# Softmax with relative bias: partitions re-split over batch and head, three seven-row buffers, and a peeled tail of unequal groups

A Trainium2 kernel in Tile, reviewed for correctness before it was run.

## The reference

~~~python
import numpy as np
def setup_inputs():
    B, H, S = (2, 8, 2112)
    max_rel = 16
    return {'logits': np.random.randn(B, H, S, S).astype(np.float32), 'rel_bias': np.random.randn(H, 2 * max_rel + 1).astype(np.float32)}
def reference(logits, rel_bias):
    B, H, S, _ = logits.shape
    max_rel = 16
    pos = np.arange(S)
    rel = pos[:, None] - pos[None, :]
    rel_clipped = np.clip(rel, -max_rel, max_rel) + max_rel
    bias = rel_bias[:, rel_clipped].copy()
    logits = logits + bias[None, :, :, :]
    logits = logits - logits.max(axis=-1, keepdims=True)
    exp = np.exp(logits)
    return (exp / exp.sum(axis=-1, keepdims=True)).astype(np.float32)
import numpy as _np_drawn
_drawn = setup_inputs
def setup_inputs():
    _np_drawn.random.seed(92544728)
    return _drawn()
~~~

## The kernel before

This version passed the check below.

~~~python
from contextlib import ExitStack
import concourse.bass as bass
import concourse.tile as tile
from concourse import bass_utils, mybir
from concourse._compat import with_exitstack
FP32 = mybir.dt.float32
I32 = mybir.dt.int32
ACTF = mybir.ActivationFunctionType
ALU = mybir.AluOpType
ENG = mybir.EngineType
@with_exitstack
def kernel_body(
    ctx: ExitStack,
    tc: tile.TileContext,
    logits: bass.AP,
    rel_bias: bass.AP,
    out: bass.AP,
):
    nc = tc.nc
    P = 128
    B, H, S, S2 = logits.shape
    assert S == S2
    MR = 16
    W = 2 * MR + 1
    RP = H * S // P
    NB = S // RP
    assert NB * RP == S and RP * P == H * S and P // NB == H
    FW = S + RP - 1
    BIG = 3.0e38
    NBUF = 4
    R = 6
    M = NBUF // B
    G = M * R
    K = RP // G
    assert K * G == RP
    SW = S + G - 1
    DV = 4
    io = ctx.enter_context(tc.tile_pool(name="io", bufs=1))
    X = [io.tile([P, R * S], FP32, tag=f"X{b}", name=f"X{b}") for b in range(NBUF)]
    F2 = io.tile([P, SW + 1], FP32, tag="F2", name="F2")
    pid = io.tile([P, 2], I32, tag="pid", name="pid")
    own = io.tile([P, W + 2 * NB + 1], FP32, tag="own", name="own")
    rbK, rest, reg = own[:, 0:W], own[:, W : W + NB], own[:, W + NB : W + 2 * NB + 1]
    nmax = io.tile([P, NBUF * R], FP32, tag="nmax", name="nmax")
    tot = io.tile([P, NBUF * R], FP32, tag="tot", name="tot")
    rec = io.tile([P, NBUF * R], FP32, tag="rec", name="rec")
    num = rec[:, 0 : NB + 1]
    ps = ctx.enter_context(tc.tile_pool(name="ps", bufs=1, space=bass.MemoryType.PSUM))
    F = ps.tile([P, 2560], FP32, tag="F", name="F")
    Z = ps.tile([P, 512], FP32, tag="Z", name="Z")
    zc = [0]
    def small(n):
        zc[0] += 16 * -(-n // 16)
        return Z[:, zc[0] - 16 * -(-n // 16) : zc[0] - 16 * -(-n // 16) + n]
    eq, lt = (small(NB) for _ in range(2))
    hsel = small(H)
    le, gt = (small(NB + 1) for _ in range(2))
    qh = small(2)
    def view(t, offset, dims):
        return bass.AP(tensor=t.tensor, offset=t.offset + offset, ap=[[list(t.ap[0])[0], P]] + dims)
    def rows(t, k, m):
        return bass.AP(
            tensor=t.tensor, offset=t.offset + (m // M) * (H * S * S) + (m % M) * R * S + k * (G * S), ap=[[RP * S, P], [1, R * S]],
        )
    with tc.tile_critical(no_gpsimd_drain=True):
        ld = [nc.alloc_semaphore(f"ld{b}") for b in range(NBUF)]
        st = [nc.alloc_semaphore(f"st{b}") for b in range(NBUF)]
        added = nc.alloc_semaphore("added")
        expd = nc.alloc_semaphore("expd")
        scaled = nc.alloc_semaphore("scaled")
        inv = nc.alloc_semaphore("inv")
        inv2 = nc.alloc_semaphore("inv2")
        rb = nc.alloc_semaphore("rb")
        zero = nc.alloc_semaphore("zero")
        idx = nc.alloc_semaphore("idx")
        dve = nc.alloc_semaphore("dve")
        def take(eng, sem, n):
            eng.wait_ge(sem, n).then_inc(sem, -n)
        def load(k, m):
            nc.sync.dma_start(out=X[m][:, :], in_=rows(logits, k, m)).then_inc(ld[m], 16)
        def store(k, m):
            take(nc.scalar, scaled, R)
            nc.scalar.dma_start(out=rows(out, k, m), in_=X[m][:, :]).then_inc(st[m], 16)
        for m in range(NBUF):
            load(0, m)
        with nc.Fori(0, K - 1, 1, engines=[ENG.SP]) as k:
            for m in range(NBUF):
                take(nc.sync, st[m], 16)
                load(k + 1, m)
        for m in range(NBUF):
            take(nc.sync, st[m], 16)
        v = nc.vector
        done = [0]
        def then(ins):
            done[0] += 1
            ins.then_inc(dve, 1)
        def settle():
            take(v, dve, done[0])
            done[0] = 0
        Q = 32
        step = list(F2.ap[0])[0]
        T = F2[:, 0 : H * W]
        v.memset(T, 0.0).then_inc(zero, 1)
        nc.scalar.wait_ge(zero, 1)
        nc.scalar.dma_start(
            out=bass.AP(tensor=F2.tensor, offset=F2.offset, ap=[[Q * step, P // Q], [1, H * W]]),
            in_=bass.AP(tensor=rel_bias.tensor, offset=rel_bias.offset, ap=[[0, P // Q], [1, H * W]]),
        ).then_inc(rb, 16)
        nc.gpsimd.iota(pid[:, :], pattern=[[0, 2]], base=0, channel_multiplier=1).then_inc(idx, 1)
        nc.gpsimd.iota(
            num, pattern=[[1, NB + 1]], base=0, channel_multiplier=0,
            allow_small_or_imprecise_dtypes=True,
        ).then_inc(idx, 1)
        v.wait_ge(idx, 2)
        then(v.tensor_scalar(out=pid[:, 0:1], in0=pid[:, 0:1], scalar1=NB - 1, scalar2=None, op0=ALU.bitwise_and))
        then(v.tensor_scalar(out=pid[:, 1:2], in0=pid[:, 1:2], scalar1=4, scalar2=H - 1,
                             op0=ALU.logical_shift_right, op1=ALU.bitwise_and))
        settle()
        then(v.tensor_copy(out=qh, in_=pid[:, :]))
        settle()
        q, h = qh[:, 0:1], qh[:, 1:2]
        for o, n, s, op in ((eq, NB, q, ALU.is_equal), (lt, NB, q, ALU.is_lt), (hsel, H, h, ALU.is_equal),
                            (le, NB + 1, q, ALU.is_le), (gt, NB + 1, q, ALU.is_gt)):
            then(v.tensor_scalar(out=o, in0=num[:, 0:n], scalar1=s, scalar2=None, op0=op))
        v.wait_ge(rb, 16)
        then(v.stream_shuffle(out=T, in_=T, mask=[0] * Q))
        settle()
        heads = view(F2, H * W, [[W, H], [1, W]])
        then(v.tensor_tensor(out=heads, in0=view(F2, 0, [[W, H], [1, W]]), in1=view(hsel, 0, [[1, H], [0, W]]),
                             op=ALU.mult))
        settle()
        then(v.tensor_reduce(out=rbK, in_=view(F2, H * W, [[1, W], [W, H]]), axis=mybir.AxisListType.X, op=ALU.add))
        settle()
        low, high = rbK[:, W - 1 : W], rbK[:, 0:1]
        C0 = RP - 1 - MR
        bands = view(F, C0, [[RP, NB], [1, W]])
        then(v.tensor_scalar(out=rest, in0=lt, scalar1=low, scalar2=None, op0=ALU.mult))
        then(v.tensor_scalar(out=reg, in0=le, scalar1=low, scalar2=None, op0=ALU.mult))
        settle()
        then(v.scalar_tensor_tensor(out=rest, in0=gt[:, 0:NB], scalar=high, in1=rest, op0=ALU.mult, op1=ALU.add))
        then(v.scalar_tensor_tensor(out=reg, in0=gt, scalar=high, in1=reg, op0=ALU.mult, op1=ALU.add))
        then(v.tensor_tensor(out=bands, in0=view(eq, 0, [[1, NB], [0, W]]), in1=view(rbK, W - 1, [[0, NB], [-1, W]]),
                             op=ALU.mult))
        settle()
        then(v.tensor_tensor(out=bands, in0=bands, in1=view(rest, 0, [[1, NB], [0, W]]), op=ALU.add))
        then(v.tensor_copy(out=view(F, C0 + W, [[RP, NB - 1], [1, RP - W]]),
                           in_=view(reg, 1, [[1, NB - 1], [0, RP - W]])))
        then(v.tensor_copy(out=F[:, 0:C0], in_=reg[:, 0:1].to_broadcast([P, C0])))
        last = C0 + W + (NB - 1) * RP
        then(v.tensor_copy(out=F[:, last:FW], in_=reg[:, NB : NB + 1].to_broadcast([P, FW - last])))
        settle()
        def window(k):
            then(v.tensor_copy(out=F2[:, 0:SW], in_=F[:, bass.ds(RP - G - k * G, SW)]))
            settle()
        def row(m, i):
            return X[m][:, i * S : (i + 1) * S]
        def col(t, m, i, n=1):
            c = m * R + i
            return t[:, c : c + n]
        def add(m):
            take(v, ld[m], 16)
            for i in range(R):
                x = G - 1 - (m % M) * R - i
                v.tensor_tensor_reduce(
                    out=row(m, i), in0=row(m, i), in1=F2[:, x : x + S],
                    scale=-1.0, scalar=BIG, op0=ALU.add, op1=ALU.min, accum_out=col(nmax, m, i),
                ).then_inc(added, 1)
        def exps(m):
            for i in range(R):
                if i < R - 1:
                    nc.scalar.wait_ge(added, i + 1)
                else:
                    take(nc.scalar, added, R)
                nc.scalar.activation(
                    out=row(m, i), in_=row(m, i), func=ACTF.Exp, scale=-1.0, bias=col(nmax, m, i),
                    accum_out=col(tot, m, i),
                ).then_inc(expd, 1)
        def scale_one(m, i):
            v.tensor_scalar_mul(out=row(m, i), in0=row(m, i), scalar1=col(rec, m, i)).then_inc(scaled, 1)
        def scale(m):
            v.wait_ge(expd, DV)
            v.reciprocal(out=col(rec, m, 0, DV), in_=col(tot, m, 0, DV)).then_inc(inv, 1)
            take(v, inv, 1)
            for i in range(DV // 2):
                scale_one(m, i)
            take(v, expd, R)
            v.reciprocal(out=col(rec, m, DV, R - DV), in_=col(tot, m, DV, R - DV)).then_inc(inv2, 1)
            for i in range(DV // 2, DV):
                scale_one(m, i)
        def scale_rest(m):
            take(nc.scalar, inv2, 1)
            for i in range(DV, R):
                nc.scalar.activation(
                    out=row(m, i), in_=row(m, i), func=ACTF.Copy, scale=col(rec, m, i),
                ).then_inc(scaled, 1)
        with nc.Fori(0, K, 1, engines=[ENG.DVE]) as k:
            window(k)
            for m in range(NBUF):
                add(m)
                scale(m)
        with nc.Fori(0, K, 1, engines=[ENG.Activation]) as k:
            for m in range(NBUF):
                exps(m)
                scale_rest(m)
                store(k, m)
_INS = ['logits', 'rel_bias']
_OUTS = [((2, 8, 2112, 2112), 'float32')]
def kernel(**inputs):
    import numpy as _np
    import concourse.bacc as _bacc
    import concourse.tile as _tile
    from concourse import mybir as _mybir
    from concourse.bass_utils import run_bass_kernel_spmd as _run
    nc = _bacc.Bacc("TRN2", target_bir_lowering=False, num_devices=1)
    arrays, args = {}, []
    for name in _INS:
        a = _np.ascontiguousarray(inputs[name])
        if a.dtype.kind in "iu":
            a = a.astype(_np.int64)
        arrays[f"in_{name}_dram"] = a
        args.append(nc.dram_tensor(f"in_{name}_dram", a.shape, _mybir.dt.from_np(a.dtype), kind="ExternalInput").ap())
    for i, (shape, dtype) in enumerate(_OUTS):
        dt = _mybir.dt.from_np(_np.dtype(dtype))
        args.append(nc.dram_tensor(f"out_{i}_dram", shape, dt, kind="ExternalOutput").ap())
    with _tile.TileContext(nc) as tc:
        kernel_body(tc, *args)
    r = _run(nc, [arrays], core_ids=[0])
    got = tuple(r.results[0][f"out_{i}_dram"] for i in range(len(_OUTS)))
    return got[0]
~~~

## The change

The change gives each partition 264 consecutive rows of one (batch, head) pair instead of 132 rows in each of two batches. It replaces four six-row buffers with three seven-row buffers, which makes each DMA outside the tail larger. The 264 rows do not divide by 21, so twelve full trips are followed by a peeled tail of 6, 4 and 2 rows, which shrinks so that the last stores are short. The helpers now take a first row and a row count, and ScalarE scales up to two rows of each group.

~~~diff
--- before.py
+++ after.py
@@ -21,21 +21,22 @@
     B, H, S, S2 = logits.shape
     assert S == S2
     MR = 16
     W = 2 * MR + 1
-    RP = H * S // P
+    RP = B * H * S // P
     NB = S // RP
-    assert NB * RP == S and RP * P == H * S and P // NB == H
+    assert NB * RP == S and NB & (NB - 1) == 0 and P // NB == B * H
     FW = S + RP - 1
     BIG = 3.0e38
-    NBUF = 4
-    R = 6
-    M = NBUF // B
-    G = M * R
+    NBUF = 3
+    R = 7
+    G = NBUF * R
     K = RP // G
-    assert K * G == RP
+    TAIL = (6, 4, 2)
+    TG = sum(TAIL)
+    assert K * G + TG == RP and len(TAIL) == NBUF
     SW = S + G - 1
-    DV = 4
+    ACT_ROWS = 2
     io = ctx.enter_context(tc.tile_pool(name="io", bufs=1))
     X = [io.tile([P, R * S], FP32, tag=f"X{b}", name=f"X{b}") for b in range(NBUF)]
     F2 = io.tile([P, SW + 1], FP32, tag="F2", name="F2")
     pid = io.tile([P, 2], I32, tag="pid", name="pid")
@@ -57,12 +58,10 @@
     le, gt = (small(NB + 1) for _ in range(2))
     qh = small(2)
     def view(t, offset, dims):
         return bass.AP(tensor=t.tensor, offset=t.offset + offset, ap=[[list(t.ap[0])[0], P]] + dims)
-    def rows(t, k, m):
-        return bass.AP(
-            tensor=t.tensor, offset=t.offset + (m // M) * (H * S * S) + (m % M) * R * S + k * (G * S), ap=[[RP * S, P], [1, R * S]],
-        )
+    def rows(t, first, n):
+        return bass.AP(tensor=t.tensor, offset=t.offset + first * S, ap=[[RP * S, P], [1, n * S]])
     with tc.tile_critical(no_gpsimd_drain=True):
         ld = [nc.alloc_semaphore(f"ld{b}") for b in range(NBUF)]
         st = [nc.alloc_semaphore(f"st{b}") for b in range(NBUF)]
         added = nc.alloc_semaphore("added")
@@ -75,19 +74,24 @@
         idx = nc.alloc_semaphore("idx")
         dve = nc.alloc_semaphore("dve")
         def take(eng, sem, n):
             eng.wait_ge(sem, n).then_inc(sem, -n)
-        def load(k, m):
-            nc.sync.dma_start(out=X[m][:, :], in_=rows(logits, k, m)).then_inc(ld[m], 16)
-        def store(k, m):
-            take(nc.scalar, scaled, R)
-            nc.scalar.dma_start(out=rows(out, k, m), in_=X[m][:, :]).then_inc(st[m], 16)
-        for m in range(NBUF):
-            load(0, m)
+        def load(first, m, n):
+            nc.sync.dma_start(out=X[m][:, 0 : n * S], in_=rows(logits, first, n)).then_inc(ld[m], 16)
+        def store(first, m, n):
+            take(nc.scalar, scaled, n)
+            nc.scalar.dma_start(out=rows(out, first, n), in_=X[m][:, 0 : n * S]).then_inc(st[m], 16)
+        def tail(m):
+            return K * G + sum(TAIL[:m]), m, TAIL[m]
+        for m in range(NBUF):
+            load(m * R, m, R)
         with nc.Fori(0, K - 1, 1, engines=[ENG.SP]) as k:
             for m in range(NBUF):
                 take(nc.sync, st[m], 16)
-                load(k + 1, m)
+                load((k + 1) * G + m * R, m, R)
+        for m in range(NBUF):
+            take(nc.sync, st[m], 16)
+            load(*tail(m))
         for m in range(NBUF):
             take(nc.sync, st[m], 16)
         v = nc.vector
         done = [0]
@@ -112,9 +116,9 @@
             allow_small_or_imprecise_dtypes=True,
         ).then_inc(idx, 1)
         v.wait_ge(idx, 2)
         then(v.tensor_scalar(out=pid[:, 0:1], in0=pid[:, 0:1], scalar1=NB - 1, scalar2=None, op0=ALU.bitwise_and))
-        then(v.tensor_scalar(out=pid[:, 1:2], in0=pid[:, 1:2], scalar1=4, scalar2=H - 1,
+        then(v.tensor_scalar(out=pid[:, 1:2], in0=pid[:, 1:2], scalar1=NB.bit_length() - 1, scalar2=H - 1,
                              op0=ALU.logical_shift_right, op1=ALU.bitwise_and))
         settle()
         then(v.tensor_copy(out=qh, in_=pid[:, :]))
         settle()
@@ -148,62 +152,74 @@
         then(v.tensor_copy(out=F[:, 0:C0], in_=reg[:, 0:1].to_broadcast([P, C0])))
         last = C0 + W + (NB - 1) * RP
         then(v.tensor_copy(out=F[:, last:FW], in_=reg[:, NB : NB + 1].to_broadcast([P, FW - last])))
         settle()
-        def window(k):
-            then(v.tensor_copy(out=F2[:, 0:SW], in_=F[:, bass.ds(RP - G - k * G, SW)]))
+        def window(first, n):
+            then(v.tensor_copy(out=F2[:, 0 : S + n - 1], in_=F[:, bass.ds(RP - n - first, S + n - 1)]))
             settle()
         def row(m, i):
             return X[m][:, i * S : (i + 1) * S]
         def col(t, m, i, n=1):
             c = m * R + i
             return t[:, c : c + n]
-        def add(m):
+        def add(m, n, x):
             take(v, ld[m], 16)
-            for i in range(R):
-                x = G - 1 - (m % M) * R - i
+            for i in range(n):
                 v.tensor_tensor_reduce(
-                    out=row(m, i), in0=row(m, i), in1=F2[:, x : x + S],
+                    out=row(m, i), in0=row(m, i), in1=F2[:, x - i : x - i + S],
                     scale=-1.0, scalar=BIG, op0=ALU.add, op1=ALU.min, accum_out=col(nmax, m, i),
                 ).then_inc(added, 1)
-        def exps(m):
-            for i in range(R):
-                if i < R - 1:
+        def exps(m, n):
+            for i in range(n):
+                if i < n - 1:
                     nc.scalar.wait_ge(added, i + 1)
                 else:
-                    take(nc.scalar, added, R)
+                    take(nc.scalar, added, n)
                 nc.scalar.activation(
                     out=row(m, i), in_=row(m, i), func=ACTF.Exp, scale=-1.0, bias=col(nmax, m, i),
                     accum_out=col(tot, m, i),
                 ).then_inc(expd, 1)
+        def share(n):
+            return max(1, n - ACT_ROWS)
         def scale_one(m, i):
             v.tensor_scalar_mul(out=row(m, i), in0=row(m, i), scalar1=col(rec, m, i)).then_inc(scaled, 1)
-        def scale(m):
-            v.wait_ge(expd, DV)
-            v.reciprocal(out=col(rec, m, 0, DV), in_=col(tot, m, 0, DV)).then_inc(inv, 1)
+        def scale(m, n):
+            d = share(n)
+            v.wait_ge(expd, d)
+            v.reciprocal(out=col(rec, m, 0, d), in_=col(tot, m, 0, d)).then_inc(inv, 1)
             take(v, inv, 1)
-            for i in range(DV // 2):
+            for i in range(d // 2):
                 scale_one(m, i)
-            take(v, expd, R)
-            v.reciprocal(out=col(rec, m, DV, R - DV), in_=col(tot, m, DV, R - DV)).then_inc(inv2, 1)
-            for i in range(DV // 2, DV):
+            take(v, expd, n)
+            v.reciprocal(out=col(rec, m, d, n - d), in_=col(tot, m, d, n - d)).then_inc(inv2, 1)
+            for i in range(d // 2, d):
                 scale_one(m, i)
-        def scale_rest(m):
+        def scale_rest(m, n):
             take(nc.scalar, inv2, 1)
-            for i in range(DV, R):
+            for i in range(share(n), n):
                 nc.scalar.activation(
                     out=row(m, i), in_=row(m, i), func=ACTF.Copy, scale=col(rec, m, i),
                 ).then_inc(scaled, 1)
         with nc.Fori(0, K, 1, engines=[ENG.DVE]) as k:
-            window(k)
+            window(k * G, G)
             for m in range(NBUF):
-                add(m)
-                scale(m)
+                add(m, R, G - 1 - m * R)
+                scale(m, R)
+        window(K * G, TG)
+        for m in range(NBUF):
+            first, _, n = tail(m)
+            add(m, n, RP - 1 - first)
+            scale(m, n)
         with nc.Fori(0, K, 1, engines=[ENG.Activation]) as k:
             for m in range(NBUF):
-                exps(m)
-                scale_rest(m)
-                store(k, m)
+                exps(m, R)
+                scale_rest(m, R)
+                store(k * G + m * R, m, R)
+        for m in range(NBUF):
+            first, _, n = tail(m)
+            exps(m, n)
+            scale_rest(m, n)
+            store(first, m, n)
 _INS = ['logits', 'rel_bias']
 _OUTS = [((2, 8, 2112, 2112), 'float32')]
 def kernel(**inputs):
     import numpy as _np
~~~

## The check

The check is the build for the chip, then a run in the instruction-level simulator with its race detector on. The run must end, and the outputs must be finite and agree with the reference within bounds. The ways it can end:

A. it passes
B. a data race: two accesses to the same memory (SBUF, PSUM or DRAM) that nothing orders, a PSUM bank conflict among them
C. a semaphore race: a wait that different increments can meet, or an increment or clear that is not ordered with a wait and can change what the wait sees
D. deadlock or hang: instructions wait on each other for ever, whether the build finds the cycle, the simulator stops, or the run times out
E. NaN or inf turns up in an output or on the way
F. wrong values: finite, but they differ from the reference by more than the check allows
G. a read of memory that was never written or still holds another tile's data, or an access out of bounds
H. the build refuses the kernel: no space, an operand or instruction that the hardware rules do not allow, or a check of the builder such as low-precision accumulation
I. the chip stops the program with an error

## The review, before the run

**Geometry.** `RP` = 2·8·2112/128 = 264, `NB` = 8 and `P // NB` = 16 = `B * H`. `K` = 264//21 = 12, and 12·21 + 12 = 264, so every assert holds. Partition p is b·64 + h·8 + q. The masks give q = p & 7 and h = (p >> 3) & 7, because `NB.bit_length() - 1` is 3. `hsel` needs 8 columns of `num`, which has 9.

**Space.** The X tiles take 3·59136 = 177408 bytes per partition and F2 takes 8532. The total is below the old 4·50688 plus F2. One DMA row is 59136 bytes, under 64 KiB. `F` needs `FW` = 2375 of 2560 columns. `Z` uses six 16-column slots.

**Bias table.** `C0` is 247. Bands start at 247 + 264j, gaps are 231 wide, and `last` = 2128 with 247 columns to fill. Columns 0 to 2374 are therefore all written before `window`. Row r, column c needs F[263 − r + c].

**Window in the loop.** The start is 243 − 21k, running from 243 to 12, with length 2132. The highest column read is 2374. F2 offset `G - 1 - m * R` minus i runs from 20 to 0, and 20 + 2112 = 2132 is exactly the window.

**Window in the tail.** `window(K * G, TG)` starts at 0 with length 2123. `RP - 1 - first` gives 11, 5 and 1 for the three groups, which equals 11 minus the rows before each. The reads end at 11 + 2112 = 2123, so no stale F2 column is read.

**DRAM addresses.** `rows` offsets by `first * S` with partition step `RP * S`. Loop loads cover rows 21..251 after the first 0..20, and the tail covers 252..263. Stores match. The expression `((k + 1) * G + m * R) * S` nests a product over a sum. The old code already used sums and products of the loop value.

**ld and st.** Each buffer gets 1 + 11 + 1 = 13 loads, and DVE takes `ld[m]` 12 + 1 = 13 times. There are 13 stores, and SP takes `st[m]` 11 + 1 + 1 = 13 times. A load into a buffer always follows the take for its previous store, so at most one DMA counts on each semaphore.

**added and expd.** ACT takes `added` by n before its last Exp. DVE takes `expd` by n only after that Exp, and only then starts the next adds, so no increment from another group can meet a wait. For n = 7, 6, 4, 2, `share` gives 5, 4, 2, 1. The wait on `expd` at d covers rows 0..d−1, which include every row scaled before the second wait.

**scaled, inv, inv2.** DVE contributes d and ACT n − d, and `store` takes exactly n. For n = 2, d//2 is 0, so DVE scales row 0 after the full take and ACT scales row 1. Neither reciprocal slice is empty. The next group's increments need Exps that ACT issues after its `store` take.

**Reuse of small tiles.** `nmax`, `tot` and `rec` columns recur one trip later, behind the added/expd/inv2/scaled chain. `num` shares `rec`, but its readers settle before any reciprocal. F2 is rewritten only after `expd` shows that the adds reading it have finished. The tail window sits behind the same chain and its own `settle()`.

**PSUM.** Only VectorE touches `F` and `Z`, so no bank conflict is possible.

**Deadlock.** DVE waits for ACT within one group, and ACT waits only for DVE work of that same group that needs nothing later. SP waits only on stores. The three tails use the same group sizes on SP, DVE and ACT through `tail(m)`.

**Numerics.** The negate, min, Exp and reciprocal chain is unchanged.

**Least trusted place.** The peeled tail deserves the least trust, above all its two-row group and its window offset. Both close by the counts above. What remains is the builder's handling of the nested offset expression.

Chances: A 91%, B 2%, C 1%, D 1%, E 0.5%, F 2%, G 0.5%, H 1.5%, I 0.5%.

Forecast: A.

## The result

The version passed the check. It also gave the right result on a Trainium2 chip.

## An earlier try

An earlier version of this change failed with a semaphore race:

~~~text
SemaphoreRace: The program ends on core 0 but no engine of the core is ordered after these semaphore increments. Wait for each on core 0 before the program ends (a plain Pool drain also waits for Pool's own DMAs):
  semaphore $116 tk: SP (I-78) (incremented it to 16)
~~~

From that version to this one:

~~~diff
--- before.py
+++ after.py
@@ -22,23 +22,24 @@
     assert S == S2
     MR = 16
     W = 2 * MR + 1
-    RP = H * S // P
+    RP = B * H * S // P
     NB = S // RP
-    assert NB * RP == S and RP * P == H * S and P // NB == H
+    assert NB * RP == S and NB & (NB - 1) == 0 and P // NB == B * H
     FW = S + RP - 1
     BIG = 3.0e38
-    NBUF = 4
-    R = 6
-    M = NBUF // B
-    G = M * R
+    NBUF = 3
+    R = 7
+    G = NBUF * R
     K = RP // G
-    assert K * G == RP
+    TAIL = (6, 4, 2)
+    TG = sum(TAIL)
+    assert K * G + TG == RP and len(TAIL) == NBUF
     SW = S + G - 1
-    DV = 4
+    ACT_ROWS = 2
     io = ctx.enter_context(tc.tile_pool(name="io", bufs=1))
     X = [io.tile([P, R * S], FP32, tag=f"X{b}", name=f"X{b}") for b in range(NBUF)]
     F2 = io.tile([P, SW + 1], FP32, tag="F2", name="F2")
-    pid = io.tile([P, 3], I32, tag="pid", name="pid")
+    pid = io.tile([P, 2], I32, tag="pid", name="pid")
     own = io.tile([P, W + 2 * NB + 1], FP32, tag="own", name="own")
     rbK, rest, reg = own[:, 0:W], own[:, W : W + NB], own[:, W + NB : W + 2 * NB + 1]
     nmax = io.tile([P, NBUF * R], FP32, tag="nmax", name="nmax")
@@ -58,10 +59,8 @@
     qh = small(2)
     def view(t, offset, dims):
         return bass.AP(tensor=t.tensor, offset=t.offset + offset, ap=[[list(t.ap[0])[0], P]] + dims)
-    def rows(t, k, m):
-        return bass.AP(
-            tensor=t.tensor, offset=t.offset + (m // M) * (H * S * S) + (m % M) * R * S + k * (G * S), ap=[[RP * S, P], [1, R * S]],
-        )
+    def rows(t, first, n):
+        return bass.AP(tensor=t.tensor, offset=t.offset + first * S, ap=[[RP * S, P], [1, n * S]])
     with tc.tile_critical(no_gpsimd_drain=True):
         ld = [nc.alloc_semaphore(f"ld{b}") for b in range(NBUF)]
         st = [nc.alloc_semaphore(f"st{b}") for b in range(NBUF)]
@@ -73,25 +72,25 @@
         rb = nc.alloc_semaphore("rb")
         zero = nc.alloc_semaphore("zero")
         idx = nc.alloc_semaphore("idx")
-        tk = nc.alloc_semaphore("tk")
         dve = nc.alloc_semaphore("dve")
         def take(eng, sem, n):
             eng.wait_ge(sem, n).then_inc(sem, -n)
-        def load(k, m):
-            nc.sync.dma_start(out=X[m][:, :], in_=rows(logits, k, m)).then_inc(ld[m], 16)
-        def store(k, m):
-            take(nc.scalar, scaled, R)
-            nc.scalar.dma_start(out=rows(out, k, m), in_=X[m][:, :]).then_inc(st[m], 16)
-        for m in range(NBUF):
-            if m == 3:
-                nc.sync.dma_start(out=pid[0:8, 2:3], in_=bass.AP(
-                    tensor=rel_bias.tensor, offset=rel_bias.offset, ap=[[1, 8], [1, 1]],
-                ).bitcast(I32)).then_inc(tk, 16)
-            load(0, m)
+        def load(first, m, n):
+            nc.sync.dma_start(out=X[m][:, 0 : n * S], in_=rows(logits, first, n)).then_inc(ld[m], 16)
+        def store(first, m, n):
+            take(nc.scalar, scaled, n)
+            nc.scalar.dma_start(out=rows(out, first, n), in_=X[m][:, 0 : n * S]).then_inc(st[m], 16)
+        def tail(m):
+            return K * G + sum(TAIL[:m]), m, TAIL[m]
+        for m in range(NBUF):
+            load(m * R, m, R)
         with nc.Fori(0, K - 1, 1, engines=[ENG.SP]) as k:
             for m in range(NBUF):
                 take(nc.sync, st[m], 16)
-                load(k + 1, m)
+                load((k + 1) * G + m * R, m, R)
+        for m in range(NBUF):
+            take(nc.sync, st[m], 16)
+            load(*tail(m))
         for m in range(NBUF):
             take(nc.sync, st[m], 16)
         v = nc.vector
@@ -111,17 +110,17 @@
             out=bass.AP(tensor=F2.tensor, offset=F2.offset, ap=[[Q * step, P // Q], [1, H * W]]),
             in_=bass.AP(tensor=rel_bias.tensor, offset=rel_bias.offset, ap=[[0, P // Q], [1, H * W]]),
         ).then_inc(rb, 16)
-        nc.gpsimd.iota(pid[:, 0:2], pattern=[[0, 2]], base=0, channel_multiplier=1).then_inc(idx, 1)
+        nc.gpsimd.iota(pid[:, :], pattern=[[0, 2]], base=0, channel_multiplier=1).then_inc(idx, 1)
         nc.gpsimd.iota(
             num, pattern=[[1, NB + 1]], base=0, channel_multiplier=0,
             allow_small_or_imprecise_dtypes=True,
         ).then_inc(idx, 1)
         v.wait_ge(idx, 2)
         then(v.tensor_scalar(out=pid[:, 0:1], in0=pid[:, 0:1], scalar1=NB - 1, scalar2=None, op0=ALU.bitwise_and))
-        then(v.tensor_scalar(out=pid[:, 1:2], in0=pid[:, 1:2], scalar1=4, scalar2=H - 1,
+        then(v.tensor_scalar(out=pid[:, 1:2], in0=pid[:, 1:2], scalar1=NB.bit_length() - 1, scalar2=H - 1,
                              op0=ALU.logical_shift_right, op1=ALU.bitwise_and))
         settle()
-        then(v.tensor_copy(out=qh, in_=pid[:, 0:2]))
+        then(v.tensor_copy(out=qh, in_=pid[:, :]))
         settle()
         q, h = qh[:, 0:1], qh[:, 1:2]
         for o, n, s, op in ((eq, NB, q, ALU.is_equal), (lt, NB, q, ALU.is_lt), (hsel, H, h, ALU.is_equal),
@@ -154,60 +153,72 @@
         last = C0 + W + (NB - 1) * RP
         then(v.tensor_copy(out=F[:, last:FW], in_=reg[:, NB : NB + 1].to_broadcast([P, FW - last])))
         settle()
-        def window(k):
-            then(v.tensor_copy(out=F2[:, 0:SW], in_=F[:, bass.ds(RP - G - k * G, SW)]))
+        def window(first, n):
+            then(v.tensor_copy(out=F2[:, 0 : S + n - 1], in_=F[:, bass.ds(RP - n - first, S + n - 1)]))
             settle()
         def row(m, i):
             return X[m][:, i * S : (i + 1) * S]
         def col(t, m, i, n=1):
             c = m * R + i
             return t[:, c : c + n]
-        def add(m):
+        def add(m, n, x):
             take(v, ld[m], 16)
-            for i in range(R):
-                x = G - 1 - (m % M) * R - i
+            for i in range(n):
                 v.tensor_tensor_reduce(
-                    out=row(m, i), in0=row(m, i), in1=F2[:, x : x + S],
+                    out=row(m, i), in0=row(m, i), in1=F2[:, x - i : x - i + S],
                     scale=-1.0, scalar=BIG, op0=ALU.add, op1=ALU.min, accum_out=col(nmax, m, i),
                 ).then_inc(added, 1)
-        def exps(m):
-            for i in range(R):
-                if i < R - 1:
+        def exps(m, n):
+            for i in range(n):
+                if i < n - 1:
                     nc.scalar.wait_ge(added, i + 1)
                 else:
-                    take(nc.scalar, added, R)
+                    take(nc.scalar, added, n)
                 nc.scalar.activation(
                     out=row(m, i), in_=row(m, i), func=ACTF.Exp, scale=-1.0, bias=col(nmax, m, i),
                     accum_out=col(tot, m, i),
                 ).then_inc(expd, 1)
+        def share(n):
+            return max(1, n - ACT_ROWS)
         def scale_one(m, i):
             v.tensor_scalar_mul(out=row(m, i), in0=row(m, i), scalar1=col(rec, m, i)).then_inc(scaled, 1)
-        def scale(m):
-            v.wait_ge(expd, DV)
-            v.reciprocal(out=col(rec, m, 0, DV), in_=col(tot, m, 0, DV)).then_inc(inv, 1)
+        def scale(m, n):
+            d = share(n)
+            v.wait_ge(expd, d)
+            v.reciprocal(out=col(rec, m, 0, d), in_=col(tot, m, 0, d)).then_inc(inv, 1)
             take(v, inv, 1)
-            for i in range(DV // 2):
+            for i in range(d // 2):
                 scale_one(m, i)
-            take(v, expd, R)
-            v.reciprocal(out=col(rec, m, DV, R - DV), in_=col(tot, m, DV, R - DV)).then_inc(inv2, 1)
-            for i in range(DV // 2, DV):
+            take(v, expd, n)
+            v.reciprocal(out=col(rec, m, d, n - d), in_=col(tot, m, d, n - d)).then_inc(inv2, 1)
+            for i in range(d // 2, d):
                 scale_one(m, i)
-        def scale_rest(m):
+        def scale_rest(m, n):
             take(nc.scalar, inv2, 1)
-            for i in range(DV, R):
+            for i in range(share(n), n):
                 nc.scalar.activation(
                     out=row(m, i), in_=row(m, i), func=ACTF.Copy, scale=col(rec, m, i),
                 ).then_inc(scaled, 1)
         with nc.Fori(0, K, 1, engines=[ENG.DVE]) as k:
-            window(k)
+            window(k * G, G)
             for m in range(NBUF):
-                add(m)
-                scale(m)
+                add(m, R, G - 1 - m * R)
+                scale(m, R)
+        window(K * G, TG)
+        for m in range(NBUF):
+            first, _, n = tail(m)
+            add(m, n, RP - 1 - first)
+            scale(m, n)
         with nc.Fori(0, K, 1, engines=[ENG.Activation]) as k:
             for m in range(NBUF):
-                exps(m)
-                scale_rest(m)
-                store(k, m)
+                exps(m, R)
+                scale_rest(m, R)
+                store(k * G + m * R, m, R)
+        for m in range(NBUF):
+            first, _, n = tail(m)
+            exps(m, n)
+            scale_rest(m, n)
+            store(first, m, n)
 _INS = ['logits', 'rel_bias']
 _OUTS = [((2, 8, 2112, 2112), 'float32')]
 def kernel(**inputs):
~~~

## Why

The version passed the check and gave the right result on a chip, so the question is what holds it up.

**Semaphores left at the end.** The earlier try is decisive here. It was the kernel before, which passed, with a third `pid` column and one small DMA on SP ending in `.then_inc(tk, 16)`. Nothing waited on `tk`. The tool named exactly that: "semaphore $116 tk: SP (I-78) (incremented it to 16)", with no engine ordered after it when the program ends.

In the passing version that DMA and `tk` are gone, and every remaining DMA semaphore is waited on. Each `st[m]` gets 12 + 1 = 13 stores. SP takes it 11 times in its `Fori`, once before `load(*tail(m))` and once in the last loop. Dropping that last loop would leave the tail stores' increments with nothing after them, as with `tk` (not run). `ld[m]` gets 1 + 11 + 1 loads and DVE takes it 12 + 1 times. `rb` is waited on by `v.wait_ge(rb, 16)`.

**Buffer reuse across the peeled tail.** `take(nc.sync, st[m], 16)` stands before every load that reuses `X[m]`, so the store has landed before the load overwrites its source. Only one load and one store per buffer can be in flight, so no other DMA can fill the count.

**Group sizes that differ.** `store` takes `scaled` by n. DVE contributes `share(n)` and ACT the rest: 5 + 2, 4 + 2, 2 + 2 and 1 + 1 for n = 7, 6, 4 and 2. Had that take alone kept `R`, the tail's six-row group would have waited for seven increments. The seventh could come only from a later group, whose Exps ACT issues after that take, so the program would hang (not run). The two-row group also works: `d // 2` is 0, and DVE scales row 0 only after `take(v, expd, n)`.

**Shared counters.** ACT issues a group's Exps after its `store` of the previous group has taken `scaled`. DVE starts the next adds after taking `expd`. Increments of two groups therefore never mix in `added`, `expd`, `inv2` or `scaled`.

**The window.** In the loop, `bass.ds(RP - n - first, S + n - 1)` starts at 243 − 21k, down to 12, and its highest column is 2374, the last of `FW` = 2375. In the tail it starts at 264 − 12 − 252 = 0 with 2123 columns. A full-size window there would have started at 264 − 21 − 252 = −9 (not run). `add(m, n, RP - 1 - first)` begins at 11, 5 and 1, and the highest column read is 11 + 2111 = 2122, the last one copied.

**The new split of partitions.** With `NB` = 8, p = 64b + 8h + q. The shift `NB.bit_length() - 1` is 3, and the mask `H - 1` removes b. Keeping the old shift of 4 would have given partition 8 head 0 instead of head 1, which means finite but wrong values (not run). The DRAM side needs no batch term, because `[RP * S, P]` with `RP` = 264 runs straight through both batches.

**Not settled.** No timing is shown, so whether the larger groups are faster is open. The earlier try used the old geometry, so it tells nothing about the new one. No run leaves out a wait of the passing version, so the need for each is argued from the code.

## On a chip

The simulator pass alone leaves real DMA completion times open; the Trainium skill (ScalarE: Activation LUTs) gives a measured error of up to 165 ULP for exp on inputs in [1, 2). The result states that this version was also right on a Trainium2 chip, which closes correctness for that case. How often it was run there, and how fast it is, is not shown.

## The review in hindsight

The forecast of A was right. The step nearest to the earlier try's failure was the per-buffer count: "There are 13 stores, and SP takes `st[m]` 11 + 1 + 1 = 13 times." The same kind of count shows the earlier try's fault, since its `tk` had one increment and no wait.

The second useful step was working the tail with numbers: window start 0, offsets 11, 5 and 1, and the split of each group between DVE and ACT down to n = 2. These were the places where constants changed meaning, and each was closed by a line.

The doubt kept for "the builder's handling of the nested offset expression" was closed only by the run; the build accepted it.

The review treated the `st` count as a matter of matching waits and did not say that the last loop of takes also orders the end of the program after the final stores. The count covers the case, so this is an omission of the reason and not an error.

## What to carry to other kernels

When semaphores are managed by hand, every DMA's increment needs an engine ordered after it before the program ends, including that of a DMA whose data nobody reads; the earlier try failed on one such increment. When a loop is given a peeled tail, count increments and takes per semaphore over first loads, loop trips and tail together, and derive every wait that counts rows from the tail's own group size. Wait for a buffer's store at its full count of 16 before loading into it again: the Trainium skill (DMA: Bandwidth & Descriptors) says an intermediate value does not tell which bytes have landed.
